# A change to a kernel

A Trainium2 kernel in Tile. Each change is traced through the code before it is run; then its result is given, and at the end why.

## The inputs

From the reference program:

~~~python
D_MODEL = 2048
BATCH = 1
SEQ = 256
DEPTH = 2
DEC_BATCH = 8
DEC_SEQ = 8
PAST_LEN = 2048
PAGE_SIZE = 128
S5_WIDTH = D_MODEL // 2
S5_GROUP = 16
S5_GROUPS = S5_WIDTH // S5_GROUP
S5_STATE = 64
LRU_WIDTH = D_MODEL // 2
LRU_BLOCKS = 8
LRU_BLOCK = LRU_WIDTH // LRU_BLOCKS
CONV_WIDTH = 4
LRU_C = 8.0
RET_HEADS = 8
RET_DK = 128
RET_DV = 128
RET_WIDTH = RET_HEADS * RET_DV
RET_CHUNK = 128
ROPE_BASE = 10000.0
NORM_EPS = 1e-6
GN_EPS = 1e-5
IN_SIZES = (S5_WIDTH, S5_WIDTH, LRU_WIDTH, LRU_WIDTH, RET_HEADS * RET_DK, RET_HEADS * RET_DK,
            RET_WIDTH, RET_WIDTH, D_MODEL, D_MODEL, D_MODEL)
N_IN = sum(IN_SIZES)
kernel_name = 'hybrid_s5_rglru_retention_step'
~~~

The reference program's inputs, by name, type and shape:

~~~text
x_prompt: float32 [1, 256, 2048]
x_sample: float32 [8, 8, 2048]
state_s5_re: float32 [2, 8, 64, 64]
state_s5_im: float32 [2, 8, 64, 64]
state_lru: float32 [2, 8, 1024]
state_conv: float32 [2, 8, 3, 1024]
state_ret: float32 [2, 8, 8, 128, 128]
norm_g: float32 [2, 2048]
w_in: float32 [2, 2048, 14336]
s5_lambda_re: float32 [2, 64, 64]
s5_lambda_im: float32 [2, 64, 64]
s5_log_dt: float32 [2, 64]
s5_b_re: float32 [2, 64, 64, 16]
s5_b_im: float32 [2, 64, 64, 16]
s5_c_re: float32 [2, 64, 16, 64]
s5_c_im: float32 [2, 64, 16, 64]
s5_d: float32 [2, 1024]
s5_w_glu: float32 [2, 1024, 1024]
s5_b_glu: float32 [2, 1024]
lru_conv_w: float32 [2, 4, 1024]
lru_conv_b: float32 [2, 1024]
lru_w_a: float32 [2, 8, 128, 128]
lru_b_a: float32 [2, 1024]
lru_w_x: float32 [2, 8, 128, 128]
lru_b_x: float32 [2, 1024]
lru_lambda: float32 [2, 1024]
ret_gn_g: float32 [2, 1024]
w_branch_s5: float32 [2, 1024, 2048]
w_branch_lru: float32 [2, 1024, 2048]
w_branch_ret: float32 [2, 1024, 2048]
w_out: float32 [2, 2048, 2048]
final_norm_g: float32 [2048]
~~~

## The kernel

This version passes the check below. Parts that the changes do not touch are left out, as marked.

~~~python
import math
from contextlib import ExitStack
import numpy as np
import concourse.bass as bass
import concourse.bacc as bacc
import concourse.tile as tile
from concourse import mybir
from concourse.bass_utils import run_bass_kernel_spmd
F32 = mybir.dt.float32
F32R = mybir.dt.float32r
I32 = mybir.dt.int32
AF = mybir.ActivationFunctionType
OP = mybir.AluOpType
PSUM = bass.MemoryType.PSUM
DRAM = bass.MemoryType.DRAM
DEPTH, D, W = 2, 2048, 1024
SEQ, NB, NS, PAST = 256, 8, 8, 2048
# ... lines 18 to 27 stand in the diff
PV = dict(norm=0, s5d=16, bglu=24, convw=32, convb=64, ba=72, bx=80, lam=88, gn=96, fin=104)
NPV = 120
INPUTS = ['x_prompt', 'x_sample', 'state_s5_re', 'state_s5_im', 'state_lru', 'state_conv', 'state_ret',
# ... lines 31 to 34 left out
OUTPUTS = [('y_prompt', (1, SEQ, D)), ('y_sample', (NB, NS, D)),
# ... lines 36 to 39 left out
K_ZP, K_ZS, K_GP, K_G2, K_MC, K_MB, K_VM = 0, 16, 24, 56, 88, 90, 92
NK = 100
def shape_constants():
    f = np.float32
    half = DK // 2
# ... lines 45 to 49 left out
    lg = np.log1p(-np.exp2(-5.0 - np.arange(HEADS)))
# ... lines 51 to 54 left out
    sm = np.zeros((128, NK))
# ... lines 56 to 58 left out
    for h in range(HEADS):
# ... lines 60 to 66 left out
        for s in range(4):
            v = 1.0 if s < 2 else g
            sm[:, K_GP + 4 * h + s] = v
            sm[:, K_G2 + 4 * h + s] = v * v
    for t in range(2):
        sm[:, K_MC + t] = ((p // 16) % 2 == t)
        sm[:, K_MB + t] = (p // 64 == t)
# ... lines 74 to 88 stand in the diff
    def add(self, o, a, b):
        self.tt(o, a, b, OP.add)
# ... lines 91 to 118 stand in the diff
        return self.pvv.tile(shape, dt, name=name, tag="v")
    def rt(self, shape, dt=F32, name="rt"):
        return self.pr.tile(shape, dt, name=name, tag="r")
    def ps(self, name="ps"):
        return self.pside.tile([128, 512], F32, name=name, tag="s")
# ... lines 124 to 141 left out
    def rsqrt_vec(self, out, v, t):
        self.ts(out.bitcast(I32), v.bitcast(I32), 1, OP.logical_shift_right)
        self.ts(out.bitcast(I32), out.bitcast(I32), -1.0, OP.mult, 1597463007.0, OP.add)
        for _ in range(3):
            self.mul(t, out, out)
            self.stt(t, t, -0.5, v, OP.mult, OP.mult)
            self.stt(out, t, 1.5, out, OP.add, OP.mult)
    def constants(self):
        nc, I = self.nc, self.I
# ... lines 151 to 172 stand in the diff
        self.ts(t, p[:, :NPV], 1.0, OP.mult)
        self.pv[l] = t
    def pcol(self, l, key, i):
        c = PV[key] + i
        return self.pv[l][:, c:c + 1]
    def norm_begin(self):
        self.acc = self.vt([128, T], name="acc")
        self.nacc = 0
    def norm_feed(self, k, x32, g):
        xh = self.pxg.tile([128, T], F32R, name="xh", tag=f"xh{k}")
        xl = self.pxg.tile([128, T], F32R, name="xl", tag=f"xl{k}")
        self.copy(xh, x32, scale=g)
        self.stt(xl, x32, g, xh.bitcast(F32), OP.mult, OP.subtract)
        self.xh[k], self.xl[k] = xh, xl
        self.sumsq(x32)
    def sumsq(self, x32):
        if self.nacc == 0:
            self.act(self.acc, x32, AF.Square)
        else:
            sq = self.vt([128, T], name="sq")
# ... lines 193 to 195 left out
    def norm_end(self):
        yield
        p = self.ps()
        self.nc.tensor.matmul(p[:, :T], self.ones, self.acc, start=True, stop=True)
        v = self.vt([128, T])
        t = self.vt([128, T])
        self.ts(v, p[:, :T], 1.0 / D, OP.mult, EPS, OP.add)
        self.rstd = self.pl.tile([128, T], F32, name="rstd", tag="rstd")
# ... lines 204 to 240 stand in the diff
        nxt = [0]
        def col(n=1):
# ... lines 243 to 252 stand in the diff
            b = self.wt([128, 32, 16], name="s5b")
            nc.sync.dma_start(b, I[nm][l].rearrange("(q g) p c -> (g p) q c", g=2))
            B.append(b)
# ... lines 256 to 297 left out
        lamr = self.pl.tile([128, 32], F32, name="lamr", tag="lamr")
        lami = self.pl.tile([128, 32, 2], F32, name="lami", tag="lami")
# ... lines 300 to 302 left out
        self.lamr, self.lami = lamr, lami
        nr, ni = col(), lami[:, :, 1]
        self.ts(nr, lamr, -1.0, OP.add)
        den, t2, cre, cim = col(), col(), col(), col()
# ... lines 307 to 312 left out
        self.add(cre, cre, t2)
        self.mul(cre, cre, den)
        yield
        self.mul(cim, ni, lr0)
# ... lines 317 to 334 stand in the diff
        ct = self.pct.tile([128, 2, 32, 32], F32, name="ct", tag="ct")
        self.ct = ct
        for i, nm in enumerate(('s5_c_re', 's5_c_im')):
# ... lines 338 to 420 stand in the diff
        t2 = self.pcs.tile(sh, F32, name="cs2", tag="cs2")
        g.tensor_tensor(t1, old, lr, op=OP.mult)
        g.tensor_tensor(t2, self.swap(old), li, op=OP.mult)
        g.tensor_tensor(t1, t1, new, op=OP.add)
        g.tensor_tensor(new, t1, t2, op=OP.add)
    def swap(self, a):
        ap = [list(d) for d in a.ap]
        off = a.offset + ap[2][0]
# ... lines 429 to 521 stand in the diff
        self.GH = self.ph.tile([128, 2, 8, T], F32R, name="GH", tag="H")
        for j in range(4):
            self.spawn(self.s5_gelu_pair(j))
# ... lines 525 to 535 left out
        self.act(q, q, AF.Sigmoid, scale=2.0 * math.sqrt(2.0 / math.pi))
# ... lines 537 to 551 left out
    def lru_setup(self, l):
        nc, I = self.nc, self.I
        t = self.pl.tile([128, 20, 8], F32, name="lt", tag="lt")
        lam = self.pv[l][:, PV['lam']:PV['lam'] + 8]
        cs = [t[:, i] for i in range(20)]
        na, e, s, z, q = cs[5:10]
        self.ts(na, lam, -1.0, OP.mult)
        self.tt(na, na, lam, OP.min)
        yield from self.exp_vec(e, na, cs[0:5])
        self.ts(s, e, 2.0, OP.add)
        nc.vector.reciprocal(s, s)
        self.mul(s, s, e)
        self.mul(z, s, s)
        self.ts(q, z, 1.0 / 17, OP.mult)
        for k in (15, 13, 11, 9, 7, 5, 3):
            self.stt(q, q, 1.0 / k, z, OP.add, OP.mult)
        yield
        self.stt(q, q, 1.0, s, OP.add, OP.mult)
# ... lines 570 to 576 stand in the diff
        self.lst = self.pl.tile([128, 8, 36], F32, name="lst", tag="lst")
        yield 2
        p = self.ps()
        for k in range(8):
            nc.tensor.transpose(p[:, k * 32:(k + 1) * 32], r[:, k * 128:(k + 1) * 128], self.ident[:32, :32])
        yield
        self.lin = self.pl.tile([128, 8, 32], F32, name="lin", tag="lin")
        self.copy(self.lin.rearrange("p k r -> p (k r)"), p[:, :256])
# ... lines 585 to 593 stand in the diff
        for n in range(2):
            self.mul(us[:, n, :, 3:], pt[:, n, SEQ:T].rearrange("p (b s) -> p b s", s=NS),
                     self.rstd[:, SEQ:].rearrange("p (b s) -> p b s", s=NS))
# ... lines 597 to 602 left out
        for n in range(2):
            while self.lbusy >= 2:
# ... lines 605 to 610 stand in the diff
                self.stt(xc, u[:, n, k:k + CONVW], self.pcol(l, 'convw', 8 * k + b), xc, OP.mult, OP.add)
            self.copy(self.lst[:, b, 9:12], u[:, n, SEQ:SEQ + 3])
            self.copy(self.lst[:, b, 12:36].rearrange("p (b k) -> p b k", k=3), us[:, n, :, 8:11])
            self.spawn(self.lru_blk(l, b, xc, wg[:, :, n]))
            yield
# ... lines 616 to 649 stand in the diff
        self.copy(self.lst[:, b, 1:9], h[:, S0 + 7:S0 + 85:11])
        while not self.flag.get(('zl', l, j)):
# ... lines 652 to 667 left out
    def lru_out(self, l):
        nc, O = self.nc, self.O
        yield
        o = self.rt([36, W], name="lo")
        for half in range(2):
# ... lines 673 to 682 left out
    def silu_z(self, l, store, key, j, pt):
# ... lines 684 to 691 left out
        self.flag[key, l, j] = True
# ... lines 693 to 699 left out
    def ret_qk(self, l, m, which, pt):
        nc = self.nc
        raw = self.wt([128, 2, T], name="rraw")
# ... lines 703 to 721 left out
        self.ret[which, m] = a
        self.flag[which, l, m] = True
# ... lines 724 to 728 left out
        vt = self.wt([128, 2, 2, 128], name="rvt")
# ... lines 730 to 741 left out
        nc, I, O, sm = self.nc, self.I, self.O, self.sm
# ... lines 743 to 785 left out
        vt, vs = self.ret.pop(('v', m))
        po = []
# ... lines 788 to 812 left out
        v, rs, t = (vv[:, i] for i in range(3))
# ... lines 814 to 820 left out
        on = []
# ... lines 822 to 869 left out
        self.sg[j] = g
        return
        yield
    def merge(self, br, j, pt):
        g = self.sg.pop(j)
        if br == 0:
            if j % 2 == 0:
                self.mg[j // 2] = self.pmg.tile([128, 4, T], F32, name="mg", tag="mg")
# ... lines 878 to 890 left out
    def out_proj(self, l, j, pt):
        nc = self.nc
        xo = self.xo.pop(j)
# ... lines 894 to 909 left out
        self.ytok[j] = yt
# ... lines 911 to 921 left out
        self.xo[j] = x
    def finish(self):
        nc, O = self.nc, self.O
# ... lines 925 to 930 left out
        v, rs, t = (vv[:, i] for i in range(3))
# ... lines 932 to 945 left out
    def blocks(self):
        I = self.I
        for l in range(DEPTH):
# ... lines 949 to 952 left out
            def yb(kind, k):
                return self.yhl[k // 2][:, kind, k % 2]
            def inp(col, fn, *a):
# ... lines 956 to 967 stand in the diff
                yield ('call', lambda l=l, m=m: self.spawn(self.ret_heads(l, m)), ())
                yield inp(C_Q + 256 * m, self.ret_qk, l, m, 'q')
                yield inp(C_K + 256 * m, self.ret_qk, l, m, 'k')
                yield inp(C_V + 256 * m, self.ret_v, l, m)
                yield inp(C_ZR + 256 * m, self.silu_z, l, self.szr, 'zr', m)
            for j in range(4):
                yield inp(C_Z5 + 256 * j, self.silu_z, l, self.sz5, 'z5', j)
            yield ('call', lambda l=l: self.spawn(self.s5_gelu(l)), ())
            yield from self.merge_blocks(l, 1, inp, wb['ret'], yb, C_GR)
# ... lines 977 to 982 stand in the diff
                yield ('call', self.x_prefetch, (l, j))
                yield (w_out[:, 256 * j:256 * j + 256], 16, lambda kind, k: self.M[:, kind, k],
                       self.out_proj, (l, j))
    def merge_blocks(self, l, br, inp, wb, yb, cg):
# ... lines 987 to 989 left out
        for j in range(1, 8):
            yield inp(cg + 256 * j, self.gate, j)
            yield br_blk(j - 1)
        yield br_blk(7)
# ... lines 994 to 1007 stand in the diff
        for b in self.blocks():
            if b[0] == 'call':
                calls.setdefault(nblk, []).append(b[1:])
                continue
# ... lines 1012 to 1018 stand in the diff
                t = self.praw.tile([128, 4, 256], F32, name="raw", tag="raw")
                nc.sync.dma_start(t, b[0][c * 512:(c + 1) * 512, :].rearrange("(k p) n -> p k n", p=128))
                raw[i] = t
        def prep(u):
            i, h = divmod(u, 2)
            if i < len(chunks):
                hi = self.phl.tile([128, 2, 256], F32R, name="whi", tag="whi")
                lo = self.phl.tile([128, 2, 256], F32R, name="wlo", tag="wlo")
                self.split(hi, lo, raw[i][:, 2 * h:2 * h + 2])
# ... lines 1028 to 1049 stand in the diff
                for n in range(2):
                    for kk in range(2):
                        k = 4 * c + 2 * h + kk
                        xh, xl = b[2](0, k), b[2](1, k)
                        o = pt[:, n, :T]
                        cs = slice(n * 128, (n + 1) * 128)
# ... lines 1056 to 1068 stand in the diff
    def build(self):
        tc = self.tc
        with ExitStack() as st:
            def pool(name, bufs, **k):
                return st.enter_context(tc.tile_pool(name=name, bufs=bufs, **k))
# ... lines 1074 to 1077 left out
            self.pxg = pool("pxg", 1)
            self.ph = pool("ph", 1)
            self.pmg = pool("pmg", 4)
# ... lines 1081 to 1087 stand in the diff
            self.pside = pool("pside", 4, space=PSUM)
# ... lines 1089 to 1099 stand in the diff
    arrays = {n: np.ascontiguousarray(inputs[n]) for n in INPUTS}
    arrays.update(consts)
    nc = bacc.Bacc("TRN2", target_bir_lowering=False, num_devices=1, dynamic_dma_scratch_size=1024)
    I = {n: nc.dram_tensor(n, a.shape, mybir.dt.from_np(a.dtype), kind="ExternalInput").ap()
         for n, a in arrays.items()}
    O = {n: nc.dram_tensor(n, s, F32, kind="ExternalOutput").ap() for n, s in OUTPUTS}
# ... lines 1106 to 1109 left out
~~~

## The check

Each version is built for the chip and then run in the instruction-level simulator with its race detector on. The run must end, and the outputs must be finite and agree with the reference within bounds. A version can fail by a data race, a semaphore race, a deadlock, NaN or inf, wrong values, a read of memory that it has not written, or a refusal by the build. The simulator fills memory that was never written with NaN and refuses most reads of bytes that still belong to an earlier tile. Tile gives a tile its slot at its first write; tiles of one tag take their slots in the order in which the code first writes them, while other ready work may be reordered; a deadlock over slots is found when the kernel is built.

## Change 1, to the kernel above

~~~diff
--- before.py
+++ after.py
@@ -18,10 +18,12 @@
 T = SEQ + NB * NS
 HEADS, DK = 8, 128
 EPS, GN_EPS = 1e-6, 1e-5
+SLOT, BEHIND = 3.26, 99
 C_U5, C_Z5, C_UL, C_ZL, C_Q, C_K, C_V, C_ZR = (i * W for i in range(8))
 C_G5, C_GL, C_GR = 8 * W, 8 * W + D, 8 * W + 2 * D
 N_IN = 8 * W + 3 * D
-HT = 160
+HP, HC = SEQ // 2, SEQ // 2 + 1 + 5 * NB
+HN = HC - 1
 PADW = 3 + SEQ + NB * (NS + 3)
 CONVW = PADW - 3
 S0 = 3 + SEQ
@@ -74,15 +76,20 @@
     for b in range(NB):
         sm[:64, K_VM + b] = (bj == b)
     return dict(c_rope=rope, c_dm=dm.astype(f), c_dms=dms.astype(f), c_sm=sm.astype(f),
-                c_ident=np.eye(128, dtype=f)), [float(np.exp(NS * lg[h])) for h in range(HEADS)]
+                c_ident=np.eye(128, dtype=f), c_pair=np.kron(np.eye(4), np.ones((32, 32))).astype(f)), [float(np.exp(NS * lg[h])) for h in range(HEADS)]
 class Program:
     def __init__(self, nc, tc, I, O, gamma8):
         self.nc, self.tc, self.I, self.O, self.g8 = nc, tc, I, O, gamma8
         self.gens = []
         self.flag = {}
+        self.load = dict(dve=0.0, act=0.0)
+        self.table = None
         self.xh, self.xl, self.yhl, self.szl, self.szr, self.sz5 = ({} for _ in range(6))
-        self.mg, self.sg, self.ret, self.xo, self.pv, self.ytok = ({} for _ in range(6))
+        self.mg, self.sg, self.ret, self.xo, self.pv, self.ytok, self.xin = ({} for _ in range(7))
+    def dve(self, o, rate=1.04):
+        self.load['dve'] += 0.065 + rate * 1e-3 * math.prod(o.shape[1:])
     def tt(self, o, a, b, op):
+        self.dve(o)
         self.nc.vector.tensor_tensor(o, a, b, op=op)
     def mul(self, o, a, b):
         self.tt(o, a, b, OP.mult)
@@ -91,28 +98,43 @@
     def sub(self, o, a, b):
         self.tt(o, a, b, OP.subtract)
     def ts(self, o, a, s1, op0, s2=None, op1=None):
+        self.dve(o, 0.6)
         if op1 is None:
             self.nc.vector.tensor_scalar(o, a, s1, None, op0=op0)
         else:
             self.nc.vector.tensor_scalar(o, a, s1, s2, op0=op0, op1=op1)
     def stt(self, o, a, s, b, op0, op1):
+        self.dve(o)
         self.nc.vector.scalar_tensor_tensor(o, a, s, b, op0=op0, op1=op1)
     def act(self, o, a, f, **k):
+        self.load['act'] += 0.08 + 0.92e-3 * math.prod(o.shape[1:])
+        if f not in (AF.Copy, AF.Square) and f != self.table:
+            self.load['act'] += 1.3
+            self.table = f
         self.nc.scalar.activation(o, a, f, **k)
     def copy(self, o, a, **k):
-        self.nc.scalar.activation(o, a, AF.Copy, **k)
-    def spawn(self, g):
-        self.gens.append([g, 0])
+        self.act(o, a, AF.Copy, **k)
+    def spawn(self, g, late=0):
+        e = [g, 0, late]
+        self.gens.append(e)
+        self.gens.sort(key=lambda e: e[2])
+        return e
     def step(self):
+        for k in self.load:
+            self.load[k] = max(0.0, self.load[k] - SLOT)
         for e in list(self.gens):
             if e[1] > 0:
                 e[1] -= 1
                 continue
-            try:
-                r = next(e[0])
-                e[1] = (r or 1) - 1
-            except StopIteration:
-                self.gens.remove(e)
+            if max(self.load.values()) > BEHIND:
+                continue
+            self.advance(e)
+    def advance(self, e):
+        try:
+            r = next(e[0])
+            e[1] = (r or 1) - 1
+        except StopIteration:
+            self.gens.remove(e)
     def wt(self, shape, dt=F32, name="wt"):
         return self.pw.tile(shape, dt, name=name, tag="w")
     def vt(self, shape, dt=F32, name="vt"):
@@ -151,22 +173,26 @@
         pc = self.pc
         self.ident = pc.tile([128, 128], F32, name="ident")
         nc.scalar.dma_start(self.ident, I['c_ident'])
+        self.pmask = pc.tile([128, 128], F32, name="pmask")
+        nc.scalar.dma_start(self.pmask, I['c_pair'])
         self.sm = pc.tile([128, NK], F32, name="sm")
         nc.scalar.dma_start(self.sm, I['c_sm'])
         self.ones = pc.tile([128, 128], F32, name="ones")
         nc.vector.memset(self.ones, 1.0)
     def params(self, l):
         nc, I = self.nc, self.I
-        row = self.wt([NPV, 128], name="prow")
+        q = nc.sync if l else nc.scalar
+        row = self.vt([NPV, 128], name="prow")
         def ld(key, src, n):
-            nc.scalar.dma_start(row[PV[key]:PV[key] + n, :], src.rearrange("(k p) -> k p", p=128))
+            q.dma_start(row[PV[key]:PV[key] + n, :], src.rearrange("(k p) -> k p", p=128))
         ld('norm', I['norm_g'][l], 16)
         ld('fin', I['final_norm_g'], 16)
         for key, nm in (('s5d', 's5_d'), ('bglu', 's5_b_glu'), ('convb', 'lru_conv_b'), ('ba', 'lru_b_a'),
                         ('bx', 'lru_b_x'), ('lam', 'lru_lambda'), ('gn', 'ret_gn_g')):
             ld(key, I[nm][l], 8)
-        nc.scalar.dma_start(row[PV['convw']:PV['convw'] + 32, :],
+        q.dma_start(row[PV['convw']:PV['convw'] + 32, :],
                             I['lru_conv_w'][l].rearrange("k (b p) -> (k b) p", p=128))
+        yield 2
         p = self.ps()
         nc.tensor.transpose(p[:, :NPV], row, self.ident[:NPV, :NPV])
         t = self.pc.tile([128, NPV], F32, name=f"pv{l}")
@@ -204,37 +230,26 @@
         self.rsqrt_vec(self.rstd, v, t)
     def rs2(self, n=2):
         return self.rstd[:, None, :].to_broadcast([128, n, T])
-    def load_x(self):
+    def x_load(self, q):
         nc, I = self.nc, self.I
-        xp = I['x_prompt'][0].rearrange("(c p) d -> p c d", p=128)
-        xs = I['x_sample'].rearrange("b s d -> (b s) d")
-        self.norm_begin()
-        xt = {}
-        def ld(q):
-            a = self.rt([128, 2, 512], name="xin")
-            nc.sync.dma_start(a, xp[:, :, q * 512:(q + 1) * 512])
-            b = self.wt([64, 512], name="xsin")
-            nc.scalar.dma_start(b, xs[:, q * 512:(q + 1) * 512])
-            xt[q] = (a, b)
-        ld(0)
-        ld(1)
-        for k in range(16):
-            q, c = divmod(k, 4)
-            if c == 0 and q + 2 < 4:
-                ld(q + 2)
-            a, b = xt[q]
+        a = self.rt([128, 2, 512], name="xin")
+        nc.sync.dma_start(a, I['x_prompt'][0].rearrange("(c p) d -> p c d", p=128)[:, :, q * 512:(q + 1) * 512])
+        b = self.wt([64, 512], name="xsin")
+        nc.scalar.dma_start(b, I['x_sample'].rearrange("b s d -> (b s) d")[:, q * 512:(q + 1) * 512])
+        self.xin[q] = a, b
+    def x_group(self, q):
+        nc = self.nc
+        a, b = self.xin.pop(q)
+        for c in range(4):
+            k = 4 * q + c
             p = self.ps()
             for s in range(2):
                 nc.tensor.transpose(p[:, s * 128:(s + 1) * 128], a[:, s, c * 128:(c + 1) * 128], self.ident)
             nc.tensor.transpose(p[:, 256:T], b[:, c * 128:(c + 1) * 128], self.ident[:64, :64])
+            self.norm_feed(k, p[:, :T], self.pcol(0, 'norm', k))
             x32 = self.vt([128, T], name="x32")
             self.ts(x32, p[:, :T], 1.0, OP.mult)
             nc.sync.dma_start(self.xs[0][k * 128:(k + 1) * 128, :], x32)
-            if k == 0:
-                self.params(0)
-            self.norm_feed(k, x32, self.pcol(0, 'norm', k))
-        for _ in self.norm_end():
-            pass
     def s5_setup(self, l):
         nc, I = self.nc, self.I
         t = self.rt([128, 32, 32], name="s5t")
@@ -243,10 +258,10 @@
             c = nxt[0]
             nxt[0] += n
             return t[:, c] if n == 1 else t[:, c:c + n]
-        rows = self.wt([96, 128], name="s5row")
+        rows = self.vt([96, 128], name="s5row")
         nc.sync.dma_start(rows[0:32], I['s5_lambda_re'][l].rearrange("(q g) p -> q (g p)", g=2))
         nc.sync.dma_start(rows[32:64], I['s5_lambda_im'][l].rearrange("(q g) p -> q (g p)", g=2))
-        ld = self.wt([96, 2], name="s5ld")
+        ld = self.vt([96, 2], name="s5ld")
         nc.sync.dma_start(ld[64:96], I['s5_log_dt'][l].rearrange("(q g) -> q g", g=2))
         B = []
         for nm in ('s5_b_re', 's5_b_im'):
@@ -317,18 +332,30 @@
         self.mul(t2, nr, li0)
         self.sub(cim, cim, t2)
         self.mul(cim, cim, den)
-        bb = [self.wt([128, 32, 16], name=f"bb{c}") for c in range(2)]
+        l2r = self.pl.tile([128, 32], F32, name="l2r", tag="l2r")
+        l2i = self.pl.tile([128, 32, 2], F32, name="l2i", tag="l2i")
+        self.mul(l2r, lamr, lamr)
+        self.mul(t2, ni, ni)
+        self.sub(l2r, l2r, t2)
+        self.stt(l2i[:, :, 1], lamr, 2.0, ni, OP.mult, OP.mult)
+        self.ts(l2i[:, :, 0], l2i[:, :, 1], -1.0, OP.mult)
+        self.l2r, self.l2i = l2r, l2i
+        yield
+        g = nc.gpsimd
         tmp = self.wt([128, 32, 16], name="s5bt")
-        crb = cre[:, :, None].to_broadcast([128, 32, 16])
-        cib = cim[:, :, None].to_broadcast([128, 32, 16])
-        self.mul(bb[0], B[0], crb)
-        self.mul(tmp, B[1], cib)
-        self.sub(bb[0], bb[0], tmp)
-        self.mul(bb[1], B[1], crb)
-        yield
-        self.mul(tmp, B[0], cib)
-        self.add(bb[1], bb[1], tmp)
-        self.bb = bb
+        def cmul(out, xr, xi, yr, yi):
+            yr, yi = (v[:, :, None].to_broadcast([128, 32, 16]) for v in (yr, yi))
+            g.tensor_tensor(out[:, 0], xr, yr, op=OP.mult)
+            g.tensor_tensor(tmp, xi, yi, op=OP.mult)
+            g.tensor_tensor(out[:, 0], out[:, 0], tmp, op=OP.subtract)
+            g.tensor_tensor(out[:, 1], xi, yr, op=OP.mult)
+            g.tensor_tensor(tmp, xr, yi, op=OP.mult)
+            g.tensor_tensor(out[:, 1], out[:, 1], tmp, op=OP.add)
+        bb = self.rt([128, 2, 32, 16], name="bb")
+        bl = self.rt([128, 2, 32, 16], name="bl")
+        cmul(bb, B[0], B[1], cre, cim)
+        cmul(bl, bb[:, 0], bb[:, 1], lamr, ni)
+        self.bb = bl, bb
         self.flag['bb', l] = True
     def s5_ct(self, l):
         nc, I = self.nc, self.I
@@ -338,83 +365,105 @@
             c = self.wt([128, 8, 64], name="s5c")
             nc.sync.dma_start(c, I[nm][l].rearrange("(k g) c p -> (g c) k p", g=8))
             yield 2
-            ex = self.rt([128, 8, 2, 64], name="s5ce")
             for k in range(0, 8, 4):
+                ex = self.wt([128, 4, 2, 64], name="s5ce")
                 for g in range(2):
-                    self.nc.gpsimd.tensor_scalar(ex[:, k:k + 4, g], c[:, k:k + 4],
-                                                 self.sm[:, K_MC + g:K_MC + g + 1], None, op0=OP.mult)
-            yield 2
-            for k in range(0, 8, 4):
+                    nc.gpsimd.tensor_scalar(ex[:, :, g], c[:, k:k + 4], self.sm[:, K_MC + g:K_MC + g + 1], None,
+                                            op0=OP.mult)
+                yield 2
                 p = self.ps()
                 for q in range(4):
                     nc.tensor.transpose(p[:, q * 128:(q + 1) * 128],
-                                        ex[:, k + q].rearrange("a g p -> a (g p)"), self.ident)
+                                        ex[:, q].rearrange("a g p -> a (g p)"), self.ident)
                 yield
                 self.copy(ct[:, i, 4 * k:4 * k + 16].rearrange("a q c -> a (q c)"), p,
                           scale=-1.0 if i else 1.0)
                 yield
+        self.flag['ct', l] = True
     def s5_u(self, l, j, pt):
         nc = self.nc
-        u = self.wt([128, 2, T], name="u5")
-        self.mul(u, pt[:, :, :T], self.rs2())
-        yield
-        nc.sync.dma_start(self.du[j * 256:(j + 1) * 256, :].rearrange("(n p) t -> p n t", p=128), u)
+        u = self.wt([128, 2, 2, HC], name="u5")
+        self.mul(u[:, :, :, :HP], pt[:, :, :SEQ].rearrange("p n (j r) -> p n r j", r=2),
+                 self.rstd[:, :SEQ].rearrange("p (j r) -> p r j", r=2)[:, None].to_broadcast([128, 2, 2, HP]))
+        rs = self.rstd[:, SEQ:].rearrange("p (b i r) -> p r b i", b=NB, r=2)
+        for n in range(2):
+            self.mul(u[:, n, :, HP + 1:].rearrange("p r (b e) -> p r b e", e=5)[:, :, :, 0:4],
+                     pt[:, n, SEQ:T].rearrange("p (b i r) -> p r b i", b=NB, r=2), rs)
+        nc.gpsimd.memset(u[:, :, :, HP:HC:5], 0.0)
+        yield
+        nc.sync.dma_start(self.du[j * 256:(j + 1) * 256].rearrange("(n p) r c -> p n r c", p=128), u)
         yield
         self.flag['u5', l, j] = True
-    def s5_inputs(self, l, par):
+    def s5_inputs(self, l):
         nc = self.nc
-        if par == 0:
-            self.H = self.ph.tile([128, 32, 2, HT + 1], F32, name="H", tag="H")
-        for blk in range(par, 8, 2):
-            while not self.flag.get(('u5', l, blk // 2)):
+        self.H = H = self.ph.tile([128, 32, 2, HC], F32, name="H", tag="H")
+        for j in range(4):
+            while not self.flag.get(('u5', l, j)):
                 yield
-            usf = self.pmg.tile([128, 4, T], F32, name="usf", tag="mg")
-            for kind in range(4):
-                nc.sync.dma_start(usf[kind * 32:(kind + 1) * 32],
-                                  self.du[blk * 128:(blk + 1) * 128, :].rearrange("(q c) t -> c q t", c=32))
+            ust = self.wt([128, 4, HN], name="ust")
+            for a in range(2):
+                for r in range(2):
+                    src = self.du[j * 256:(j + 1) * 256, r, :HN].rearrange("(q a c) t -> a c q t", a=2, c=32)
+                    nc.sync.dma_start(ust[a * 64 + r * 32:a * 64 + r * 32 + 32], src[a])
             while not self.flag.get(('bb', l)):
                 yield
-            yield
-            ust = self.pmg.tile([128, 4, T], F32R, name="ust", tag="mg")
-            self.copy(ust, usf)
-            bst = self.rt([128, 2, 4, 4, 32], name="bst")
-            for c in range(2):
-                for g in range(2):
-                    self.ts(bst[:, c, :, 2, g * 16:(g + 1) * 16], self.bb[c][:, 4 * blk:4 * blk + 4],
-                            self.sm[:, K_MB + g:K_MB + g + 1], OP.mult)
-            yield
-            self.sub(ust[64:128], usf[64:128], ust[64:128].bitcast(F32))
-            for c in range(2):
-                self.copy(bst[:, c, :, 0].bitcast(F32R), bst[:, c, :, 2])
-            yield
-            for c in range(2):
-                self.sub(bst[:, c, :, 1].bitcast(F32R), bst[:, c, :, 2], bst[:, c, :, 0])
-            for c in range(2):
-                nc.vector.tensor_copy(bst[:, c, :, 2:4], bst[:, c, :, 0:2])
-            yield
-            w = self.py.tile([128, 2, 4, 128], F32R, name="w5", tag="y")
-            for c in range(2):
+            for blk in (2 * j, 2 * j + 1):
+                bst = self.wt([128, 2, 4, 2, 2, 16], name="bst")
+                for c in range(2):
+                    for r in range(2):
+                        for g in range(2):
+                            nc.gpsimd.tensor_scalar(bst[:, c, :, r, g], self.bb[r][:, c, 4 * blk:4 * blk + 4],
+                                                    self.sm[:, K_MB + g:K_MB + g + 1], None, op0=OP.mult)
+                yield 2
+                w = self.wt([128, 2, 2, 128], name="w5")
                 p = self.ps()
-                for q in range(4):
-                    nc.tensor.transpose(p[:, q * 128:(q + 1) * 128],
-                                        bst[:, c, q].rearrange("a k m -> a (k m)"), self.ident)
-                self.copy(w[:, c].rearrange("a q m -> a (q m)"), p)
-            yield
-            stg = self.pmg.tile([128, 4, 2, HT], F32, name="stg", tag="mg")
-            for q in range(4):
                 for c in range(2):
-                    p = self.ps()
-                    nc.tensor.matmul(p[:, :T], w[:, c, q], ust[:, q], start=True, stop=True)
-                    if c:
-                        self.copy(self.H[:, 4 * blk + q, c, 1:], p[:, :HT])
-                        self.copy(stg[:, q, c], p[:, HT:T])
-                    else:
-                        self.ts(self.H[:, 4 * blk + q, c, 1:], p[:, :HT], 1.0, OP.mult)
-                        self.ts(stg[:, q, c], p[:, HT:T], 1.0, OP.mult)
-                if q % 2:
+                    for qq in range(2):
+                        i = 2 * c + qq
+                        nc.tensor.transpose(p[:, i * 128:(i + 1) * 128],
+                                            bst[:, c, 2 * qq:2 * qq + 2].rearrange("a q r g c -> a (q r g c)"),
+                                            self.ident)
+                while not self.flag.get(('ct', l)):
                     yield
-            nc.sync.dma_start(self.ds1[:, 8 * blk:8 * blk + 8, :], stg.rearrange("p q c t -> p (q c) t"))
-            self.flag['S', l, blk] = True
+                k0 = self.vt([128, 128], name="k0")
+                pk = self.ps()
+                for c in range(2):
+                    for q in range(4):
+                        nc.tensor.matmul(pk[q * 32:(q + 1) * 32, :128],
+                                         bst[:, c, q, 1].rearrange("a g c -> a (g c)"),
+                                         self.ct[:, c, 4 * blk:4 * blk + 4].rearrange("a q c -> a (q c)"),
+                                         start=c == 0, stop=c == 1, tile_position=(0, q * 32),
+                                         skip_group_check=True)
+                yield
+                self.copy(w.rearrange("a c q m -> a (c q m)"), p)
+                self.mul(k0, pk[:, :128], self.pmask)
+                yield
+                nc.sync.dma_start(self.dk[:, blk], k0)
+                for qq in range(2):
+                    pp = []
+                    for a in range(2):
+                        p = self.ps()
+                        for c in range(2):
+                            nc.tensor.matmul(p[:, c * HN:(c + 1) * HN], w[a * 64:a * 64 + 64, c, qq],
+                                             ust[a * 64:a * 64 + 64, 2 * (blk % 2) + qq], start=True, stop=True,
+                                             skip_group_check=True)
+                        pp.append(p)
+                    yield
+                    for a in range(2):
+                        self.copy(H[:, 4 * blk + 2 * qq + a, :, 1:],
+                                  pp[a][:, :2 * HN].rearrange("p (c t) -> p c t", c=2))
+        for c, nm in enumerate(('state_s5_re', 'state_s5_im')):
+            src = self.I[nm][l].rearrange("b (q g) p -> (b q) (g p)", g=2)
+            for hf in range(2):
+                r = self.vt([128, 128], name="h0r")
+                nc.sync.dma_start(r, src[hf * 128:(hf + 1) * 128])
+                yield 2
+                p = self.ps()
+                nc.tensor.transpose(p[:, :128], r, self.ident)
+                yield
+                a = HP + 1 + 20 * hf
+                self.copy(H[:, :, c, a:a + 16:5], p[:, :128].rearrange("p (b q) -> p q b", b=4))
+        self.spawn(self.s5_chain(l))
     def cstep(self, new, old, lr, li, sh):
         g = self.nc.gpsimd
         t1 = self.pcs.tile(sh, F32, name="cs1", tag="cs1")
@@ -429,93 +478,103 @@
         ap[2][0] = -ap[2][0]
         return bass.AP(tensor=a.tensor, offset=off, ap=ap)
     def s5_chain(self, l):
-        nc = self.nc
-        while not all(self.flag.get(('S', l, b)) for b in range(8)):
-            yield
-        H, lr2 = self.H, self.lamr[:, :, None].to_broadcast([128, 32, 2])
-        for j in range(2, HT + 1):
-            self.cstep(H[:, :, :, j], H[:, :, :, j - 1], lr2, self.lami, [128, 32, 2])
-        nc.gpsimd.tensor_copy(H[:, :, :, 0], H[:, :, :, HT])
-        yield int(HT * 1.43 / 3.26) - 16
-        h0 = self.wt([128, 32, 2, NB], name="h0")
-        for c, nm in enumerate(('state_s5_re', 'state_s5_im')):
-            src = self.I[nm][l].rearrange("b (q g) p -> (b q) (g p)", g=2)
-            for hf in range(2):
-                r = self.vt([128, 128], name="h0r")
-                nc.sync.dma_start(r, src[hf * 128:(hf + 1) * 128])
+        nc, H, g = self.nc, self.H, self.nc.gpsimd
+        g.memset(H[:, :, :, 0], 0.0)
+        lr2 = self.l2r[:, :, None].to_broadcast([128, 32, 2])
+        for j in range(1, HP):
+            self.cstep(H[:, :, :, j + 1], H[:, :, :, j], lr2, self.l2i, [128, 32, 2])
+        sh = [128, 32, NB]
+        cols = H[:, :, :, HP + 1:].rearrange("p q c (b e) -> p q c b e", e=5)
+        for i in range(4):
+            for c in range(2):
+                old, oth, new = cols[:, :, c, :, i], cols[:, :, 1 - c, :, i], cols[:, :, c, :, i + 1]
+                t1 = self.vt(sh, name="cb1")
+                t2 = self.vt(sh, name="cb2")
+                self.mul(t1, old, self.l2r[:, :, None].to_broadcast(sh))
+                self.mul(t2, oth, self.l2i[:, :, c:c + 1].to_broadcast(sh))
+                self.add(t1, t1, t2)
+                self.add(new, new, t1)
                 yield 2
-                p = self.ps()
-                nc.tensor.transpose(p[:, :128], r, self.ident)
-                yield
-                self.copy(h0[:, :, c, hf * 4:hf * 4 + 4], p[:, :128].rearrange("p (b q) -> p q b", b=4))
-        yield 6
-        yield from self.s5_y(l, 0)
-        nc.sync.dma_start(H[:, :, :, 1:].rearrange("p q c t -> p (q c) t"), self.ds1)
-        for j in range(1, SEQ - HT + 1):
-            self.cstep(H[:, :, :, j], H[:, :, :, j - 1], lr2, self.lami, [128, 32, 2])
-        a = SEQ - HT + 1
-        yield 8
-        n = 0
-        for _ in self.sample_chain(H, h0, a):
-            n += 2
-            yield 2
-        yield int((SEQ - HT) * 1.43 / 3.26) - n - 2
-        yield from self.s5_y(l, 1)
-        st = [(H[:, :, c, a - 1], self.O[('s5_re_p', 's5_im_p')[c]][l, 0], 32) for c in range(2)]
+        yield int(HP * 1.43 / 3.26) - 16
+        a = HP
+        st = [(H[:, :, c, a], self.O[('s5_re_p', 's5_im_p')[c]][l, 0], 32) for c in range(2)]
         for c in range(2):
             o = self.O[('s5_re_s', 's5_im_s')[c]][l]
             for hf in range(2):
-                st.append((H[:, :, c, a + 7 + 32 * hf:a + 7 + 32 * hf + 25:8].rearrange("p q b -> p b q"),
-                           o[4 * hf:4 * hf + 4], 128))
+                b = HP + 5 + 20 * hf
+                st.append((H[:, :, c, b:b + 16:5].rearrange("p q b -> p b q"), o[4 * hf:4 * hf + 4], 128))
         for src, dst, n in st:
-            cp = self.wt([128, 128], name="so")
+            cp = self.vt([128, 128], name="so")
             if n == 32:
-                self.ts(cp[:, :32], src, 1.0, OP.mult)
+                self.copy(cp[:, :32], src)
                 dst = dst.rearrange("(q g) p -> q (g p)", g=2)
             else:
-                self.ts(cp.rearrange("p (b q) -> p b q", b=4), src, 1.0, OP.mult)
+                self.copy(cp.rearrange("p (b q) -> p b q", b=4), src)
                 dst = dst.rearrange("b (q g) p -> (b q) (g p)", g=2)
             yield
             p = self.ps()
             nc.tensor.transpose(p[:n, :128], cp[:, :n], self.ident)
-            o = self.wt([128, 128], name="so2")
+            o = self.vt([128, 128], name="so2")
             self.copy(o[:n], p[:n, :128])
             yield
             nc.sync.dma_start(dst, o[:n])
+        while not self.flag.get(('st', l, 3)):
+            yield
+        yield from self.s5_y(l)
         self.flag['s5done', l] = True
-    def sample_chain(self, H, h0, a):
-        cols = H[:, :, :, a:a + 64].rearrange("p q c (b s) -> p q c b s", s=NS)
-        sh = [128, 32, NB]
-        for s in range(NS):
-            old = h0 if s == 0 else cols[:, :, :, :, s - 1]
-            new = cols[:, :, :, :, s]
-            for c in range(2):
-                t1 = self.vt(sh, name="cb1")
-                t2 = self.vt(sh, name="cb2")
-                self.mul(t1, old[:, :, c], self.lamr[:, :, None].to_broadcast(sh))
-                self.mul(t2, old[:, :, 1 - c], self.lami[:, :, c:c + 1].to_broadcast(sh))
-                self.add(t1, t1, t2)
-                self.add(new[:, :, c], new[:, :, c], t1)
-            yield
-    def s5_y(self, l, w):
-        nc = self.nc
+    def s5_y(self, l):
+        nc, H, g = self.nc, self.H, self.nc.gpsimd
+        k0 = self.rt([128, 8, 128], name="k0a")
+        nc.sync.dma_start(k0, self.dk)
         for half in range(2):
-            def rows(d):
-                return d[half * 512:(half + 1) * 512, w * HT:(w + 1) * HT].rearrange("(n p) t -> p n t", p=128)
-            u = self.wt([128, 4, HT], name="yu")
-            nc.sync.dma_start(u, rows(self.du))
-            y = self.wt([128, 4, HT], name="yo")
-            for b in range(4):
-                blk = half * 4 + b
-                p = self.ps()
-                for c in range(2):
-                    for q in range(4):
-                        nc.tensor.matmul(p[q * 32:(q + 1) * 32, :HT], self.ct[:, c, 4 * blk + q],
-                                         self.H[:, 4 * blk + q, c, 1:], start=c == 0, stop=c == 1,
-                                         tile_position=(0, q * 32))
-                yield
-                self.stt(y[:, b], u[:, b], self.pcol(l, 's5d', blk), p[:, :HT], OP.mult, OP.add)
-            nc.sync.dma_start(rows(self.dy), y)
+            q0 = 16 * half
+            ct = self.ct[:, :, q0:q0 + 16]
+            cl = self.rt([128, 2, 16, 32], name="cl")
+            tmp = self.wt([128, 16, 32], name="clt")
+            lr = self.lamr[:, q0:q0 + 16, None].to_broadcast([128, 16, 32])
+            li = self.lami[:, q0:q0 + 16, 1:2].to_broadcast([128, 16, 32])
+            g.tensor_tensor(cl[:, 0], ct[:, 0], lr, op=OP.mult)
+            g.tensor_tensor(tmp, ct[:, 1], li, op=OP.mult)
+            g.tensor_tensor(cl[:, 0], cl[:, 0], tmp, op=OP.add)
+            g.tensor_tensor(cl[:, 1], ct[:, 1], lr, op=OP.mult)
+            g.tensor_tensor(tmp, ct[:, 0], li, op=OP.mult)
+            g.tensor_tensor(cl[:, 1], cl[:, 1], tmp, op=OP.subtract)
+            for j in (2 * half, 2 * half + 1):
+                def rows(d):
+                    return d[j * 256:(j + 1) * 256].rearrange("(n p) r c -> p n r c", p=128)
+                u = self.wt([128, 2, 2, HC], name="yu")
+                nc.sync.dma_start(u, rows(self.du))
+                yield 2
+                y = self.wt([128, 2, T], name="yo")
+                for n in range(2):
+                    blk = 2 * j + n
+                    p = self.ps()
+                    pe, po = p[:, :HN], p[:, HN:2 * HN]
+                    nc.tensor.matmul(pe, k0[:, blk], u[:, n, 0, :HN], start=True, stop=False,
+                                     skip_group_check=True)
+                    for c in range(2):
+                        for q in range(4):
+                            m = 4 * (blk % 4) + q
+                            nc.tensor.matmul(pe[q * 32:(q + 1) * 32], cl[:, c, m], H[:, q0 + m, c, :HN],
+                                             start=False, stop=c == 1, tile_position=(0, q * 32),
+                                             skip_group_check=True)
+                    for c in range(2):
+                        for q in range(4):
+                            m = 4 * (blk % 4) + q
+                            nc.tensor.matmul(po[q * 32:(q + 1) * 32], ct[:, c, m], H[:, q0 + m, c, 1:],
+                                             start=c == 0, stop=c == 1, tile_position=(0, q * 32),
+                                             skip_group_check=True)
+                    yield
+                    d = self.pcol(l, 's5d', blk)
+                    pp = p[:, :2 * HN].rearrange("p (r t) -> p r t", r=2)
+                    self.stt(y[:, n, :SEQ].rearrange("p (j r) -> p r j", r=2), u[:, n, :, :HP], d,
+                             pp[:, :, :HP], OP.mult, OP.add)
+                    for r in range(2):
+                        def smp(v):
+                            return bass.AP(tensor=v.tensor, offset=v.offset, ap=[v.ap[0], [5, NB], [1, 4]])
+                        self.stt(y[:, n, SEQ:].rearrange("p (b i r) -> p r b i", b=NB, r=2)[:, r],
+                                 smp(u[:, n, r, HP + 1:]), d, smp(pp[:, r, HP + 1:]), OP.mult, OP.add)
+                nc.sync.dma_start(self.dy[j * 256:(j + 1) * 256, :].rearrange("(n p) t -> p n t", p=128), y)
     def s5_gelu(self, l):
         while not self.flag.get(('s5done', l)):
             yield
@@ -570,7 +629,8 @@
         self.ts(cs[10], lam, -1.0, OP.mult, 0.0, OP.max)
         self.stt(cs[10], q, 2.0, cs[10], OP.mult, OP.add)
         self.ts(cs[11], cs[10], 4.0, OP.mult)
-        self.sp4 = cs[11]
+        self.ts(cs[12], cs[10], -8.0, OP.mult)
+        self.sp4, self.sp8 = cs[11], cs[12]
         r = self.rt([32, W], name="lrow")
         nc.sync.dma_start(r[0:24], I['state_conv'][l].rearrange("b k c -> (b k) c"))
         nc.sync.dma_start(r[24:32], I['state_lru'][l])
@@ -585,9 +645,6 @@
         self.flag['lru', l] = True
     def lru_u(self, l, j, pt):
         nc, I = self.nc, self.I
-        wg = self.wt([128, 2, 2, 128], name="lw")
-        nc.sync.dma_start(wg[:, 0], I['lru_w_a'][l, 2 * j:2 * j + 2].rearrange("n c d -> c n d"))
-        nc.sync.dma_start(wg[:, 1], I['lru_w_x'][l, 2 * j:2 * j + 2].rearrange("n c d -> c n d"))
         u = self.wt([128, 2, PADW], name="lu")
         self.mul(u[:, :, 3:S0], pt[:, :, :SEQ], self.rs2()[:, :, :SEQ])
         us = u[:, :, S0:].rearrange("p n (b e) -> p n b e", e=11)
@@ -605,6 +662,10 @@
                 yield
             self.lbusy += 1
             b = 2 * j + n
+            if n == 0:
+                wg = self.wt([128, 2, 2, 128], name="lw")
+                nc.sync.dma_start(wg[:, 0], I['lru_w_a'][l, b:b + 2].rearrange("n c d -> c n d"))
+                nc.sync.dma_start(wg[:, 1], I['lru_w_x'][l, b:b + 2].rearrange("n c d -> c n d"))
             xc = self.vt([128, CONVW], name="lxc")
             self.ts(xc, u[:, n, 0:CONVW], self.pcol(l, 'convw', b), OP.mult, self.pcol(l, 'convb', b), OP.add)
             for k in range(1, 4):
@@ -616,34 +677,37 @@
     def lru_blk(self, l, b, xc, wg):
         nc = self.nc
         j, n = divmod(b, 2)
+        yield
         r = self.vt([128, CONVW], name="lr")
         i = self.vt([128, CONVW], name="li")
+        pp = []
         for k, dst, key in ((0, r, 'ba'), (1, i, 'bx')):
             p = self.ps()
             nc.tensor.matmul(p[:, :CONVW], wg[:, k], xc, start=True, stop=True)
+            pp.append((dst, p, key))
+        yield
+        for dst, p, key in pp:
             self.act(dst, p[:, :CONVW], AF.Sigmoid, bias=self.pcol(l, key, b))
+        self.mul(i, i, xc)
+        yield
+        e = self.vt([128, CONVW], name="le")
+        self.act(e, r, AF.Exp, scale=self.sp8[:, b:b + 1])
         self.act(r, r, AF.Tanh, scale=self.sp4[:, b:b + 1])
+        yield
         s = self.vt([128, CONVW + 8], name="ls")
         sq = s[:, :CONVW]
         self.act(sq, r, AF.Sqrt)
         yield
-        self.mul(i, i, xc)
-        rec = xc
-        self.ts(rec, r, 1.0, OP.add)
-        nc.vector.reciprocal(rec, rec)
-        self.ts(sq, sq, 1e-18, OP.max)
-        q = self.vt([128, CONVW], name="lq")
-        nc.vector.reciprocal(q, sq)
-        self.mul(q, q, r)
-        self.add(sq, sq, q)
-        yield
-        self.mul(sq, sq, rec)
+        self.stt(e, e, 1.0, r, OP.add, OP.mult)
+        self.ts(e, e, -1.0, OP.mult, 1.0, OP.add)
+        self.stt(sq, e, 1.0, sq, OP.add, OP.mult)
         self.mul(i, i, sq)
-        self.ts(rec, rec, 2.0, OP.mult, -1.0, OP.add)
-        nc.vector.memset(rec[:, S0 - 1:S0 + 77:11], 0.0)
+        nc.vector.memset(e[:, S0 - 1:S0 + 77:11], 0.0)
         nc.vector.tensor_copy(i[:, S0 - 1:S0 + 77:11], self.lin[:, b, 24:32])
+        yield
         h = s
-        nc.vector.tensor_tensor_scan(h[:, :CONVW], rec, i, 0.0, op0=OP.mult, op1=OP.add)
+        self.dve(sq)
+        nc.vector.tensor_tensor_scan(h[:, :CONVW], e, i, 0.0, op0=OP.mult, op1=OP.add)
         self.lbusy -= 1
         yield
         self.copy(self.lst[:, b, 0:1], h[:, SEQ - 1:SEQ])
@@ -956,12 +1020,11 @@
                 return (w_in[:, col:col + 256], 16, xn, fn, a)
             yield ('call', self.layer_start, (l,))
             for j in range(4):
+                yield inp(C_UL + 256 * j, self.lru_u, l, j)
+                yield inp(C_ZL + 256 * j, self.silu_z, l, self.szl, 'zl', j)
+            yield ('call', self.s5_begin, (l,))
+            for j in range(4):
                 yield inp(C_U5 + 256 * j, self.s5_u, l, j)
-            for z, j in ((1, 0), (1, 1), (0, 0), (0, 1), (1, 2), (0, 2), (0, 3), (1, 3)):
-                if z:
-                    yield inp(C_ZL + 256 * j, self.silu_z, l, self.szl, 'zl', j)
-                else:
-                    yield inp(C_UL + 256 * j, self.lru_u, l, j)
             yield from self.merge_blocks(l, 0, inp, wb['lru'], yb, C_GL)
             yield ('call', self.ret_begin, ())
             for m in range(4):
@@ -977,6 +1040,7 @@
             for j in range(4):
                 yield (w_glu[:, 256 * j:256 * j + 256], 8, lambda kind, k: self.GH[:, kind, k],
                        self.s5_glu, (l, j))
+            yield ('call', self.next_layer, (l + 1,))
             yield from self.merge_blocks(l, 2, inp, wb['s5'], yb, C_G5)
             yield ('call', self.norm_begin, ())
             for j in range(8):
@@ -994,14 +1058,22 @@
     def layer_start(self, l):
         self.nl = self.lbusy = 0
         self.lhalf = {}
-        for g in (self.s5_setup(l), self.s5_ct(l), self.lru_setup(l), self.s5_inputs(l, 0),
-                  self.s5_inputs(l, 1), self.s5_chain(l)):
-            self.spawn(g)
-        if l + 1 < DEPTH:
-            self.spawn(self.late_params(l + 1))
-    def late_params(self, l):
-        yield 20
-        self.params(l)
+        if l == 0:
+            self.spawn(self.lru_setup(l))
+            self.spawn(self.first_setup())
+    def first_setup(self):
+        yield 18
+        self.spawn(self.s5_setup(0), 1)
+        yield 16
+        self.spawn(self.s5_ct(0), 1)
+    def s5_begin(self, l):
+        self.spawn(self.s5_inputs(l), 1)
+    def next_layer(self, l):
+        if l < DEPTH:
+            yield from self.params(l)
+            self.spawn(self.lru_setup(l), 1)
+            self.spawn(self.s5_setup(l), 1)
+            self.spawn(self.s5_ct(l), 1)
     def stream(self, ahead=3, halves=3):
         nc = self.nc
         chunks, calls, nblk = [], {}, 0
@@ -1012,7 +1084,9 @@
             for c in range(b[1] // 4):
                 chunks.append((nblk, c, b))
             nblk += 1
-        raw, hl = {}, {}
+        first = [x for p in zip(chunks[0:4], chunks[4:8]) for x in p]
+        chunks[:8] = first
+        raw, hl, pts = {}, {}, {}
         def load(i):
             if i < len(chunks):
                 _, c, b = chunks[i]
@@ -1028,22 +1102,46 @@
                 hl[u] = hi, lo
                 if h:
                     del raw[i]
-        def run(fn, a):
+        def run(fn, a, now=False):
             g = fn(*a)
-            if g is not None:
-                self.spawn(g)
-        for i in range(ahead + 1):
-            load(i)
+            if hasattr(g, '__next__'):
+                e = self.spawn(g)
+                if now:
+                    self.advance(e)
+                    e[1] += 1
+        def call(nb):
+            for fn, a in calls.pop(nb, []):
+                run(fn, a)
+        pre = self.params(0)
+        next(pre)
+        self.x_load(0)
+        load(0)
+        load(1)
+        self.x_load(1)
+        load(2)
+        load(3)
+        for _ in pre:
+            pass
+        self.norm_begin()
+        self.x_group(0)
         for u in range(halves):
             prep(u)
-        done = None
+        self.x_load(2)
+        self.x_group(1)
+        done = []
         for i, (nb, c, b) in enumerate(chunks):
-            load(i + ahead + 1)
+            if i:
+                load(i + ahead)
             if c == 0:
-                for fn, a in calls.get(nb, []):
-                    run(fn, a)
-                pt = self.pmain.tile([128, 2, 512], F32, name="pt", tag="pt")
-            nk = b[1]
+                call(nb)
+                pts[nb] = self.pmain.tile([128, 2, 512], F32, name="pt", tag="pt")
+            if i in (2, 4):
+                self.x_group(i // 2 + 1)
+                if i == 2:
+                    self.x_load(3)
+                else:
+                    self.spawn(self.norm_end())
+            nk, pt = b[1], pts[nb]
             for h in range(2):
                 prep(2 * i + h + halves)
                 hi, lo = hl.pop(2 * i + h)
@@ -1056,13 +1154,13 @@
                         nc.tensor.matmul(o, hi[:, kk, cs], xh, start=k == 0, stop=False)
                         nc.tensor.matmul(o, hi[:, kk, cs], xl, start=False, stop=False)
                         nc.tensor.matmul(o, lo[:, kk, cs], xh, start=False, stop=k == nk - 1)
-            if done:
-                run(*done)
-                done = None
+            if done and i >= done[0][0]:
+                run(*done.pop(0)[1:], now=True)
             self.step()
             if c == nk // 4 - 1:
-                done = (b[3], b[4] + (pt,))
-        run(*done)
+                done.append((i + 1, b[3], b[4] + (pts.pop(nb),)))
+        for d in done:
+            run(*d[1:])
         while self.gens:
             self.step()
         self.finish()
@@ -1081,7 +1179,7 @@
             self.py = pool("py", 4)
             self.praw = pool("praw", 4)
             self.phl = pool("phl", 4)
-            self.pw = pool("pw", 11)
+            self.pw = pool("pw", 10)
             self.pvv = pool("pvv", 8)
             self.pr = pool("pr", 3)
             self.pmain = pool("pmain", 2, space=PSUM)
@@ -1089,11 +1187,10 @@
             dr = pool("scratch", 1, space=DRAM)
             st.enter_context(tc.manual_schedule())
             self.xs = [dr.tile([D, T], F32, name=f"xs{l}") for l in range(DEPTH)]
-            self.du = dr.tile([W, T], F32, name="du")
+            self.du = dr.tile([W, 2, HC], F32, name="du")
+            self.dk = dr.tile([128, 8, 128], F32, name="dk")
             self.dy = dr.tile([W, T], F32, name="dy")
-            self.ds1 = dr.tile([128, 64, HT], F32, name="ds1")
             self.constants()
-            self.load_x()
             self.stream()
 def kernel(**inputs):
     consts, gamma8 = shape_constants()
~~~

### Trace

1. Hunks in order.
- Constants: `HP=128`, `HC=169`, `HN=168`; `SLOT`, `BEHIND`; `c_pair`.
- Helpers: load counters, `spawn` sorts on `late`, `advance` is split out.
- `constants`: `pmask`, 512 B. `params`: generator, row now tag "v".
- x loading: `x_load`/`x_group`; `norm_feed` reads PSUM.
- `s5_setup`: `rows`, `ld` on tag "v"; `l2r`, `l2i` in `pl`; `bb`, `bl` on tag "r", on GPSIMD.
- `s5_ct`: `ex` on tag "w". `s5_u`, `s5_inputs`: pair layout, `du` [W,2,169], `dk`, H [128,32,2,169].
- `s5_chain`, `s5_y`: one pass, `cl`, `k0a`, even/odd outputs in one bank.
- LRU: `sp8`, new gate arithmetic, two side banks held over a yield.
- Stream: block order, first 8 chunks interleaved, `pts`, `done` list; `pw` 11 to 10.

2. Startup. `next(pre)` issues the DMAs and stops at `yield 2`; `for _ in pre` finishes, so `pv[0]` exists before `x_group(0)` calls `pcol(0,...)`. `ident` comes from `constants()`. Tag "r" has 3 slots: xin 0 and 1 are live, xin 2 is loaded after group 0, xin 3 at i=2 after group 2.

3. Is every `xh[k]` written before its matmul? Order is (0,0),(1,0),(0,1),(1,1),... i=0,1 use k 0..3 (group 0). i=2,3 use 4..7 (group 1, before the loop). i=4,5 use 8..11 (group 2, made at i=2). i=6,7 use 12..15 (group 3, made at i=4). Each write precedes its read.

4. Raw chunks: 0..3 are loaded first; i loads i+3, and `prep(2i+h+3)` reaches chunk i+2. Live raws are at most 4 against 4 slots.

5. `pt` slots, 2 of two banks each. nb 0 finishes at i=6 and is appended with 7; at i=7 `run(..., now=True)` emits its reads. nb 2 first writes at i=8, in the slot those reads free. nb 1 (i=7) runs at i=8 and nb 3 starts at i=12. Is `rstd` assigned by i=7? `norm_end` is spawned at i=4, passes its bare `yield` in that step and assigns `rstd` at i=5. `BEHIND` 99 is not approached by these few operations. Closed by `self.spawn(self.norm_end())` at i=4.

6. `norm_feed(k, p[:, :T], ...)`: `stt(xl, x32, g, xh...)` has one PSUM tensor input, legal. The first `sumsq` is a Square on ScalarE. The later branch is left out; nothing is claimed for it.

7. Pair layout. Prompt t=2j+r goes to u[r][j], j 0..127. Samples go to 129+5b+i, i 0..3, b=7 ending at 167. `HP:HC:5` clears 128,133,...,168, nine columns, so all 169 columns are written before the DMA to `du`. The u5 operands have three free dims: [r,b,i] matches on both inputs and the output.

8. `ust`: 256 rows as q*64+a*32+c, partition a*64+r*32+c. `w` rows from `(q r g c)` are q*64+r*32+g*16+c: equal. For blk=2j+1, index `2*(blk%2)+qq` gives q 2..3, correct. State index 4*blk+2*qq+a agrees. r=0 uses `bl`=λB on the even input, r=1 uses B on the odd: S=λBu_e+Bu_o. The two 64-row tiles write different `ps` tiles, so different banks, which satisfies the Trainium skill's PSUM page on row tiles.

9. PSUM starts in `pp`: c=1's start clears bits of the bank, but c=0 is already complete and its data remain. 2*168=336 columns fit 512.

10. H: `H[...,1:]` takes 168 columns, indices 1..168; the chain writes 0. Initial sample states go to 129+5b (129,134,139,144, then 149..164). `cols` of 40 splits as 8×5; i=0 makes 130+5b from 129+5b; i=3 makes 133+5b. Output reads b=133 and 153: 153,158,163,168, inside 169. Prompt chain: j=1 updates H[2] from H[1]; j=127 updates H[128], read by `a = HP`. The factor is λ²: lr²−li² and 2·lr·li, as written. Tile orders the DVE and GPSIMD accesses to H.

11. `k0`: lhsT [128,32] of B (r=1), rhs 128 columns of `ct`; rows q*32, quadrants separate, start per quadrant, c=1 accumulates. Blocks with other q are removed by `pmask`; other groups vanish through the two masks. Re(CB)=br·cr−bi·ci, since `ct[1]` is negated. The ct wait precedes the read: `while not self.flag.get(('ct', l))`.

12. `s5_y`: does `po` with start=True spoil `pe`? `k0` starts all quadrants, eight `cl` matmuls accumulate, and only then does `po` start; TensorE writes land in issue order, and first_mm clears bits, not data. pe is finished. c=0 of po sets its columns' bits, c=1 adds. cl: real ct0·lr+ct1·li, negated imaginary ct1·lr−ct0·li, as coded. pe column j reads H[j], the state before; po reads H[j+1]. `smp` reaches 5·7+3=38, inside the 40 columns of `u` and the 39 of `pp`.

13. LRU: t=tanh(4sr), a=exp(−8sr); 1−(a+1)t=a, and √(1−a²)=(1+a)√t. `stt(sq, e, 1.0, sq, OP.add, OP.mult)` gives that. `i*xc` now precedes; xc is no longer overwritten by `rec`. The loss of the square-root refinement leaves table-level error, small beside a usual bound.

14. Slots. Tag "r": `s5t`, `bb`, `bl` fill three, then `s5t` is freed after `cmul`; in `s5_y`, `k0a` and two `cl` fill three. Would retention tiles block it? It starts only after `('st', l, 3)`; the setter is left out. Tag "s": neighbouring `lru_blk`s are staggered one step, so about two held, plus `s5_inputs` one while awaiting ct and `s5_ct` one: four of four. Tag "v": two blocks hold about 7, xc being dead before `e` is written; `rows` and `ld` add two in layer 0, but their readers start on PE, not behind the blocked ScalarE write. Tight, with no cycle shown.

15. Is GH ready for the GLU blocks? Layer 0: s5_begin i=32, glu at 32+16+48+64+16+48=224. Inputs end near 110, chain and outputs near 178, `s5_y` near 195. It has margin.

16. Space: H +2048, pmask +512, l2r/l2i +384 per `pl` slot, against one "w" slot less (`lu`, 2·347·4=2776). With one `pl` slot that is about 160 B net growth, since the `lu` slot is padded to a multiple of 32 B; pool totals are left out, so the sum cannot be formed.

17. Layer 1: `next_layer` follows the GLU blocks, so `lamr`, `ct` and H of layer 0 are no longer read; `params(1)` runs long before `out_proj`.

18. Forecast: no fault is found. The riskiest access is `po`'s start in `pe`'s bank, closed by `pe` finishing first; the remaining risk is slot pressure on tags "v", "s" and "r". A pass is expected, with deadlock as the main alternative.

Verdict before the run: it passes the check (chance of passing: 73 in 100).

### Result

The version deadlocked.

~~~text
DeadlockException: Deadlock detected!
Tile le_1327 (needed by I-1328, InstActivation from kernel.py::114) is waiting for a slot of tag 'v' of pool 'pvv' (bufs=8); all of that tag's slots are held by le_1267, li_1179, li_1228, lr_1178, lr_1227, ls_1325, s5ld_1277, s5row_1274.
Tile raw_1426 (needed by I-1427, InstDMACopy from kernel.py::1094) is waiting for a slot of tag 'raw' (without tag= or offset=, a tile's tag is its name) of pool 'praw' (bufs=4); all of that tag's slots are held by raw_1233, raw_1283, raw_1330, raw_1373.
If the tiles on a line above must be live at the same time, raise bufs= for their tag or give some of them another tag.
  line 1203, in kernel: with tile.TileContext(nc) as tc:
~~~

## Trying a fix

`le_1327` is a block's `e`, written by ScalarE, and all eight "v" slots are taken: one block holds `lr_1178`, `li_1179`, `le_1267`, `ls_1325`; the next holds `lr_1227`, `li_1228`; setup holds `s5row_1274`, `s5ld_1277`. Nine are needed. Step 14 counted seven plus two, but trusted readers on PE. Those readers and the first block's `stt` are emitted in later steps, likely behind weight splits and matmuls that need the blocked ScalarE; the second line fits, with four raws unconsumed and `raw_1426` waiting. Moving `rows` and `ld` to `vt` set it off. They need slots outside "v". Tag "r" has three larger ones, free of `xin` and `lrow` by then, while `s5t` is first written later; "w" just lost a slot. The other printed `vt` uses stay.

~~~diff
--- before.py
+++ after.py
@@ -259,8 +259,8 @@
             nxt[0] += n
             return t[:, c] if n == 1 else t[:, c:c + n]
-        rows = self.vt([96, 128], name="s5row")
+        rows = self.rt([96, 128], name="s5row")
         nc.sync.dma_start(rows[0:32], I['s5_lambda_re'][l].rearrange("(q g) p -> q (g p)", g=2))
         nc.sync.dma_start(rows[32:64], I['s5_lambda_im'][l].rearrange("(q g) p -> q (g p)", g=2))
-        ld = self.vt([96, 2], name="s5ld")
+        ld = self.rt([96, 2], name="s5ld")
         nc.sync.dma_start(ld[64:96], I['s5_log_dt'][l].rearrange("(q g) -> q g", g=2))
         B = []
~~~

Two overlapping blocks then need seven of eight "v" slots, so `le` finds one. Space does not grow: an "r" slot already holds 4096 B. On "r", `rows`, `ld` and either `lrow` or `s5t` make three of three, provided the left-out lines finish with `rows` and `ld` before `s5t` is written. The risks are a left-out "r" user in layer 1 and a later slot shortage, such as `k0` beside the last blocks, that this deadlock hid. Chance of passing: 62 in 100.

The patched version passed the check.

The pass confirms that freeing two "v" slots removes the deadlock, and no second one appeared; it was not run on a chip. The patch cures the fault and keeps the change. It adds no explicit wait, though on tag "r" the two tiles may themselves wait for a slot. In layer 0 the proviso about `s5t` was too strict: once `lrow` is released, `rows`, `ld` and `s5t` may be live together, and it is `bb` and then `bl` that need the slots of `rows` and `ld`. It gives up two "r" slots briefly during each `s5_setup`. The queueing behind ScalarE and the last reads of `rows` and `ld` rested on left-out lines. The two moves were not tested separately.

## Why change 1 failed

The deciding rule is that a slot needed for a first write must be released by work that does not stand behind that write. It comes from Tile giving a slot at first write: a first write with no free slot cannot go ahead, and whatever needs that write, or, under `tc.manual_schedule()` as here, stands behind it on its engine, cannot free a slot for it. Before the change both setup tiles used `self.wt`, which kept them off the tag that the LRU blocks fill.

On a chip. The build stops while the instructions are being ordered, so no program exists and nothing reaches a chip.

The trace in hindsight. Step 14 went wrong. It had both counts, "two blocks hold about 7" and "`rows` and `ld` add two", against `pool("pvv", 8)`, yet it closed with "Tight, with no cycle shown".

It excused the excess with "their readers start on PE, not behind the blocked ScalarE write". Those readers are in left-out lines, and the independence of the engines was assumed. The printed code argues against it: `prep` calls `self.split` for each half chunk, TensorE consumes `hi` and `lo` in the main loop, and `norm_feed` shows such a split passing through ScalarE.

The stagger was also printed. Each `lru_blk` yields between Exp and Sqrt, `while self.lbusy >= 2` admits two blocks, and `first_setup` starts `s5_setup(0)` after `yield 18`, while layer 0's LRU blocks are still being issued. Step 18 did name slot pressure on "v" as a risk, but ranked it below a pass. The patched version shows that tag "r" could hold both setup tiles.

To carry over. When a change moves tiles held across yields onto a tag that staggered generators already use, add up the live tiles at each first write. If the sum exceeds `bufs`, follow each holder's last reader through every engine's issue order, including the main stream's shared preparation work, before calling it free.
